# A change to a kernel

A Trainium2 kernel in Tile. Each change is traced through the code before it is run; then its result is given, and at the end why.

## The inputs

From the reference program:

~~~python
D_MODEL = 2048
BATCH = 1
SEQ = 512
DEPTH = 1
MIX_WIDTH = D_MODEL
ATTN_WIDTH = MIX_WIDTH // 2
LRU_WIDTH = MIX_WIDTH - ATTN_WIDTH
HEAD_DIM = 64
N_Q_HEADS = ATTN_WIDTH // HEAD_DIM
N_KV_HEADS = 4
Q_PER_KV = N_Q_HEADS // N_KV_HEADS
WINDOW = 128
BLOCK = 128
ROPE_THETA = 10000.0
LRU_BLOCK = 64
N_LRU_BLOCKS = LRU_WIDTH // LRU_BLOCK
CONV_WIDTH = 4
CONV_PAD_LEFT = 2
CONV_PAD_RIGHT = CONV_WIDTH - 1 - CONV_PAD_LEFT
LRU_C = 8.0
PEER_HEADS = 8
PEER_QDIM = 256
PEER_HALF = PEER_QDIM // 2
N_KEYS = 128
N_EXPERTS = N_KEYS * N_KEYS
PEER_TOPK = 16
PEER_CHUNK = 128
EPS = 1e-6
NEG = -1e30
Q_COLS = N_Q_HEADS * HEAD_DIM
KV_COLS = N_KV_HEADS * HEAD_DIM
IN_COLS = Q_COLS + 2 * KV_COLS + 2 * LRU_WIDTH
kernel_name = "hymba_swa_rglru_peer_encoder"
~~~

The reference program's inputs, by name, type and shape:

~~~text
x: float32 [1, 512, 2048]
g_mix: float32 [1, 2048]
w_in: float32 [1, 2048, 3584]
sink: float32 [1, 16]
conv_w: float32 [1, 4, 1024]
conv_b: float32 [1, 1024]
fwd_wa: float32 [1, 16, 64, 64]
fwd_ba: float32 [1, 1024]
fwd_wx: float32 [1, 16, 64, 64]
fwd_bx: float32 [1, 1024]
fwd_lam: float32 [1, 1024]
bwd_wa: float32 [1, 16, 64, 64]
bwd_ba: float32 [1, 1024]
bwd_wx: float32 [1, 16, 64, 64]
bwd_bx: float32 [1, 1024]
bwd_lam: float32 [1, 1024]
g_attn_out: float32 [1, 1024]
g_lru_out: float32 [1, 1024]
w_out: float32 [1, 2048, 2048]
g_ffn: float32 [1, 2048]
w_pq: float32 [1, 2048, 2048]
sub_k1: float32 [1, 8, 128, 128]
sub_k2: float32 [1, 8, 128, 128]
u_emb: float32 [1, 16384, 2048]
v_emb: float32 [1, 16384, 2048]
g_final: float32 [2048]
~~~

## The kernel

This version passes the check below. Parts that the changes do not touch are left out, as marked.

~~~python
from contextlib import ExitStack
import numpy as np
import concourse.bass as bass
import concourse.tile as tile
from concourse import mybir
from concourse._compat import with_exitstack
F32 = mybir.dt.float32
F32R = mybir.dt.float32r
I32 = mybir.dt.int32
U32 = mybir.dt.uint32
AF = mybir.ActivationFunctionType
ALU = mybir.AluOpType
AX = mybir.AxisListType
PSUM = bass.MemoryType.PSUM
DRAM = bass.MemoryType.DRAM
S = 512
D = 2048
KD = D // 128
NT = S // 128
EPS = 1e-6
NEG = -1e30
NQ = 16
NKV = 4
HD = 64
NH = 8
TOPK = 16
NSLOT = NH * TOPK
NBLK = 128
GRP = 4
NG = NBLK // GRP
DT = 3
DW = DT * 128
TB = 32
NTB = DW // TB
C_GMIX = 0
C_CW = 16
C_CB = 48
C_BA = 56
C_BX = 72
C_LAM = 88
C_GA = 104
C_GB = 112
NCOL = 120
# ... lines 44 to 67 left out
):
    nc = tc.nc
    V, A, P, T = nc.vector, nc.scalar, nc.gpsimd, nc.tensor
    def pool(name, bufs=1, side="left", **kw):
        es = ExitStack()
        p = es.enter_context(tc.tile_pool(name=name, bufs=bufs, side=side, reuse_waits="tile", **kw))
        ctx.callback(es.close)
        return p, es.close
    ctx.enter_context(tc.manual_schedule())
    const, _ = pool("const")
    rawp, _ = pool("raw", bufs=2)
    hip, _ = pool("hi", bufs=2)
    lop, _ = pool("lo", bufs=2)
    stat, _ = pool("stat", bufs=2)
    psA = ctx.enter_context(tc.tile_pool(name="psA", bufs=4, space=PSUM))
    psB = ctx.enter_context(tc.tile_pool(name="psB", bufs=2, space=PSUM))
    psC = ctx.enter_context(tc.tile_pool(name="psC", bufs=2, space=PSUM))
    dram = ctx.enter_context(tc.tile_pool(name="dram", bufs=1, space=DRAM))
    gd = dram.tile([128, NTB, NBLK, TB], F32, name="gd")
    id_sb = const.tile([128, 128], F32, name="id_sb")
    io_sb = const.tile([128, 128], F32, name="io_sb")
    eps_sb = const.tile([128, 1], F32, name="eps_sb")
    cols_sb = const.tile([128, NCOL], F32, name="cols_sb")
    def col(c):
        return cols_sb[:, c:c + 1]
    srcs = []
    w1_order = [0, 2]
    for ct in range(2, 8):
# ... lines 96 to 99 left out
    for c in (2, 0, 1):
        for kq in range(4):
            srcs.append((w2[c, kq], "p k c -> p (k c)"))
    for half in (1, 0):
        for c in range(4):
            for kq in range(2):
                srcs.append((w_out[c, 2 * half + kq], "p k c -> p (k c)"))
    for c in range(4):
        for kq in range(4):
            srcs.append((w_pq[c, kq], "p k c -> p (k c)"))
    vv = v_emb.rearrange("(g j e) (c n) -> g c e j n", j=GRP, e=128, n=512)
    def usrc(g):
        return [(u_t[g * GRP + j], None) for j in range(GRP)]
    def vsrc(g):
        return [(vv[g, c], "v") for c in range(4)]
    srcs += usrc(0) + usrc(1)
    for g in range(NG):
        srcs += vsrc(g)
        if g + 2 < NG:
            srcs += usrc(g + 2)
    N1 = 16
    st = {"next": 0, "split": 0, "n3": N1, "xp": None}
    parts = {}
    def split(i):
        src, how = srcs[i]
        raw = rawp.tile([128, D], F32, tag="raw", name="raw")
        if how == "v":
            nc.sync.dma_start(out=raw.rearrange("p (j n) -> p j n", j=GRP), in_=src)
        elif how is None:
            nc.sync.dma_start(out=raw, in_=src)
        else:
            nc.sync.dma_start(out=raw, in_=src.rearrange(how))
        extra = i < st["n3"] and i % 3 == 2
        hi = (st["xp"] if extra else hip).tile([128, D], F32R, tag="hi", name="hi")
        lo = (st["xp"] if extra else lop).tile([128, D], F32R, tag="lo", name="lo")
        A.copy(hi, raw)
        V.tensor_tensor(lo, raw, hi.bitcast(F32), op=ALU.subtract)
        parts[i] = (hi, lo)
    def ahead(n):
        while st["split"] < min(st["next"] + n, len(srcs)):
            split(st["split"])
            st["split"] += 1
    def take(n=2):
        ahead(3 if st["next"] + 2 < st["n3"] else n)
        i = st["next"]
        st["next"] += 1
        return parts.pop(i)
    def mm3(ps, ah, al, bh, bl, first, last):
        T.matmul(ps, ah, bh, start=first, stop=False)
        T.matmul(ps, ah, bl, start=False, stop=False)
        T.matmul(ps, al, bh, start=False, stop=last)
    def rstd_of(ssq, n, w=1):
        r = stat.tile([128, w], F32, tag=f"rstd{w}", name="rstd")
        A.activation(out=r, in_=ssq, func=AF.Sqrt, scale=1.0 / n, bias=eps_sb)
        V.reciprocal(out=r, in_=r)
        return r
    xgp, xg_close = pool("xg")
    ytl, ytl_close = pool("ytl", side="right")
# ... lines 158 to 160 left out
    xh = xgp.tile([128, KD, S], F32R, name="xh")
    xl = xgp.tile([128, KD, S], F32R, name="xl")
    ylh = ytl.tile([128, 8, S], F32R, name="ylh")
    yll = ytl.tile([128, 8, S], F32R, name="yll")
    rstd = const.tile([128, NT], F32, name="rstd")
    rstd8 = const.tile([128, NT], F32, name="rstd8")
    rstdb = const.tile([128, NT], F32, name="rstdb")
    rstda = const.tile([128, NT], F32, name="rstda")
    nc.sync.dma_start(out=cols_sb, in_=cols)
    V.memset(eps_sb, EPS)
    for u in range(4):
        raw = xsp.tile([128, D], F32, tag="xs", name="xs")
        nc.sync.dma_start(out=raw, in_=xt[u].rearrange("p k t -> p (k t)"))
        for kk in range(4):
# ... lines 175 to 184 left out
    P.dma_start(out=id_sb, in_=ident)
    P.dma_start(out=io_sb, in_=iota)
    ssq = stat.tile([128, NT], F32, name="ssq")
    for tt in range(NT):
        raw = xsp.tile([128, D], F32, tag="xs", name="xs")
        nc.sync.dma_start(out=raw, in_=x[tt * 128:(tt + 1) * 128, :])
        A.activation(out=raw, in_=raw, func=AF.Square, accum_out=ssq[:, tt:tt + 1])
    r4 = rstd_of(ssq, D, NT)
    V.tensor_copy(rstd, r4)
    V.tensor_scalar(out=rstd8, in0=r4, scalar1=HD ** -0.5, scalar2=None, op0=ALU.mult)
# ... lines 195 to 197 left out
    rbc = lru1.tile([128, S], F32, name="rbc")
    ones = lru1.tile([128, 128], F32, name="ones")
    sp2 = lru1.tile([128, 16], F32, name="sp2")
    sp4 = lru1.tile([128, 16], F32, name="sp4")
    hb = lru1.tile([128, 32], F32, name="hb")
    gwt = [lru1.tile([128, 4, 128], F32, name=f"gwt{i}") for i in range(2)]
    xrp = lru1.tile([128, S + 3], F32, name="xrp")
# ... lines 205 to 208 left out
    def load_gw(ct):
        t = gwt[ct % 2]
        P.dma_start(out=t[0:64, :, 0:64], in_=gw[ct, 0:64])
        P.dma_start(out=t[64:128, :, 64:128], in_=gw[ct, 64:128])
    load_gw(0)
    load_gw(1)
    V.tensor_scalar(out=hb, in0=cols_sb[:, C_BA:C_BA + 32], scalar1=0.5, scalar2=None, op0=ALU.mult)
    lam = cols_sb[:, C_LAM:C_LAM + 16]
    nl = lru2.tile([128, 16], F32, name="nl")
    sg = lru2.tile([128, 16], F32, name="sg")
    t1 = lru2.tile([128, 16], F32, name="t1")
    t2 = lru2.tile([128, 16], F32, name="t2")
    V.tensor_scalar(out=nl, in0=lam, scalar1=-1.0, scalar2=None, op0=ALU.mult)
    V.tensor_tensor(sg, lam, nl, op=ALU.min)
    A.activation(out=sg, in_=sg, func=AF.Sigmoid)
    V.tensor_scalar(out=t1, in0=sg, scalar1=-1.0, scalar2=2.0, op0=ALU.mult, op1=ALU.add)
    V.reciprocal(out=t1, in_=t1)
    V.tensor_tensor(t1, t1, sg, op=ALU.mult)
    V.tensor_tensor(t2, t1, t1, op=ALU.mult)
    V.tensor_scalar(out=sp2, in0=t2, scalar1=1.0 / 17, scalar2=None, op0=ALU.mult)
    for n in (15, 13, 11, 9, 7, 5, 3):
        V.scalar_tensor_tensor(out=sp2, in0=sp2, scalar=1.0 / n, in1=t2, op0=ALU.add, op1=ALU.mult)
    V.scalar_tensor_tensor(out=sp2, in0=sp2, scalar=1.0, in1=t1, op0=ALU.add, op1=ALU.mult)
    V.tensor_scalar(out=nl, in0=nl, scalar1=0.0, scalar2=None, op0=ALU.max)
    V.scalar_tensor_tensor(out=sp2, in0=sp2, scalar=2.0, in1=nl, op0=ALU.mult, op1=ALU.add)
    V.tensor_scalar(out=sp2, in0=sp2, scalar1=2.0, scalar2=None, op0=ALU.mult)
    V.tensor_scalar(out=sp4, in0=sp2, scalar1=-2.0, scalar2=None, op0=ALU.mult)
    def proj_cm(pp=psB, tag="B"):
        hi, lo = take()
        ps = pp.tile([128, S], F32, tag=tag, name="ps_cm")
        for k in range(KD):
            c = slice(k * 128, (k + 1) * 128)
            mm3(ps, hi[:, c], lo[:, c], xh[:, k, :], xl[:, k, :], k == 0, k == KD - 1)
        return ps
    ps_y = psC.tile([128, NT], F32, tag="C", name="ps_y")
    cvs, gls, gpss, seqs, hs, pend = {}, {}, {}, {}, {}, []
    def lru_conv(ct, ps):
        V.tensor_tensor(xrp[:, 2:2 + S], ps, rbc, op=ALU.mult)
        cv = lru2.tile([128, S], F32, tag="cv", name="cv", bufs=2)
        V.tensor_scalar(out=cv, in0=xrp[:, 0:S], scalar1=col(C_CW + ct), scalar2=col(C_CB + ct),
                        op0=ALU.mult, op1=ALU.add)
        for j in range(1, 4):
            V.scalar_tensor_tensor(out=cv, in0=xrp[:, j:j + S], scalar=col(C_CW + 8 * j + ct),
                                   in1=cv, op0=ALU.mult, op1=ALU.add)
        cvs[ct] = cv
    def lru_gates(ct):
        gps = []
        for g in range(4):
            p = psA.tile([128, S], F32, tag="A", name=f"ps_gate{g}")
            T.matmul(p, gwt[ct % 2][:, g, :], cvs[ct], start=True, stop=True)
            gps.append(p)
        gpss[ct] = gps
        if ct + 2 < 8:
            load_gw(ct + 2)
    def lru_act(ct):
        gps = gpss.pop(ct)
        q = []
        for d in range(2):
            c = 8 * d + ct
            e = lru2.tile([128, S], F32, tag=f"e{d}", name=f"e{d}")
            ti = lru2.tile([128, S], F32, tag=f"i{d}", name=f"i{d}")
            A.activation(out=e, in_=gps[2 * d], func=AF.Tanh, scale=0.5, bias=hb[:, c:c + 1])
            A.activation(out=ti, in_=gps[2 * d + 1], func=AF.Tanh, scale=0.5, bias=hb[:, 16 + c:17 + c])
            q.append([e, ti])
        for d in range(2):
            c = 8 * d + ct
            s = lru2.tile([128, S], F32, tag=f"s{d}", name=f"s{d}")
            A.activation(out=s, in_=q[d][0], func=AF.Tanh, scale=sp2[:, c:c + 1], bias=sp2[:, c:c + 1])
            q[d].append(s)
        for d in range(2):
            c = 8 * d + ct
            e = q[d][0]
            A.activation(out=e, in_=e, func=AF.Exp, scale=sp4[:, c:c + 1], bias=sp4[:, c:c + 1])
        for d in range(2):
            w = lru2.tile([128, S], F32, tag=f"w{d}", name=f"w{d}")
            A.activation(out=w, in_=q[d][2], func=AF.Sqrt)
            q[d].append(w)
        seqs[ct] = q
    def lru_scan(ct):
        q = seqs.pop(ct)
        cv = cvs.pop(ct)
        for e, ti, s, w in q:
            V.scalar_tensor_tensor(out=s, in0=e, scalar=1.0, in1=s, op0=ALU.add, op1=ALU.mult)
        for e, ti, s, w in q:
            V.scalar_tensor_tensor(out=w, in0=e, scalar=1.0, in1=w, op0=ALU.add, op1=ALU.mult)
        for e, ti, s, w in q:
            V.scalar_tensor_tensor(out=ti, in0=ti, scalar=1.0, in1=cv, op0=ALU.add, op1=ALU.mult)
        for e, ti, s, w in q:
            V.tensor_scalar(out=s, in0=s, scalar1=-1.0, scalar2=1.0, op0=ALU.mult, op1=ALU.add)
        for e, ti, s, w in q:
            V.scalar_tensor_tensor(out=w, in0=w, scalar=0.5, in1=ti, op0=ALU.mult, op1=ALU.mult)
        for d, (e, ti, s, w) in enumerate(q):
            sl = (slice(None), slice(None, None, -1)) if d else (slice(None), slice(None))
            V.tensor_tensor_scan(out=e[sl], data0=s[sl], data1=w[sl], initial=0.0, op0=ALU.mult, op1=ALU.add)
        h = lru2.tile([128, S], F32, tag="h", name="h", bufs=2)
        V.tensor_tensor(h, q[0][0], q[1][0], op=ALU.add)
        hs[ct] = h
    def lru_gelu(ct):
        A.activation(out=gls[ct], in_=gls[ct], func=AF.Gelu_apprx_tanh)
    def lru_out(ct):
        y, gl = hs.pop(ct), gls.pop(ct)
        V.tensor_tensor(y, y, gl, op=ALU.mult)
        ysq = lru2.tile([128, S], F32, tag="ysq", name="ysq")
        P.tensor_tensor(ysq, y, y, op=ALU.mult)
        A.activation(out=ylh[:, ct, :], in_=y, func=AF.Copy, scale=col(C_GB + ct))
        V.scalar_tensor_tensor(out=yll[:, ct, :], in0=y, scalar=col(C_GB + ct),
                               in1=ylh[:, ct, :].bitcast(F32), op0=ALU.mult, op1=ALU.subtract)
        pend.append((ct, ysq))
    def y_ssq(ct, ysq):
        for tt in range(NT):
            T.matmul(ps_y[:, tt:tt + 1], ysq[:, tt * 128:(tt + 1) * 128], ones[:, 0:1],
                     start=(ct == 0 and tt == 0), stop=(ct == 7 and tt == NT - 1))
    def gate_in(ct, ps):
        gl = lru2.tile([128, S], F32, tag="gl", name="gl", bufs=2)
        V.tensor_tensor(gl, ps, rbc, op=ALU.mult)
        gls[ct] = gl
    def flush_ssq():
        while pend:
            y_ssq(*pend.pop(0))
    ps_0 = proj_cm(psA, "A")
    ps_1 = proj_cm(psA, "A")
    ps_g = proj_cm()
    ps_rb = psC.tile([128, S], F32, tag="C", name="ps_rb")
    for tt in range(NT):
        rb = lru2.tile([128, 128], F32, tag="rb", name="rb", bufs=2)
        V.tensor_scalar(out=rb, in0=ones, scalar1=rstd[:, tt:tt + 1], scalar2=None, op0=ALU.mult)
        T.matmul(ps_rb[:, tt * 128:(tt + 1) * 128], rb, id_sb, start=True, stop=True)
    V.tensor_copy(rbc, ps_rb)
    lru_conv(0, ps_0)
    lru_gates(0)
    lru_act(0)
    lru_conv(1, ps_1)
    gate_in(0, ps_g)
    lru_scan(0)
    for ct in range(2, 9):
        if ct < 8:
            ps_r = proj_cm()
        else:
            ps_g = proj_cm()
        flush_ssq()
        lru_gates(ct - 1)
        lru_gelu(ct - 2)
        lru_act(ct - 1)
        if ct < 8:
# ... lines 353 to 358 left out
    def piece(c_units, lh, ll, outer=None):
        ps = [psA.tile([128, 512], F32, tag="A", name=f"ps_p{tt}") for tt in range(NT)]
        nk = 4 * c_units
        for kq in range(c_units):
            hi, lo = take()
            todo = [(kk, tt) for kk in range(4) for tt in range(NT)]
            if kq == 0 and outer:
                todo = [(kk, tt) for tt in outer for kk in range(4)]
            for kk, tt in todo:
                k = 4 * kq + kk
                c = slice(kk * 512, (kk + 1) * 512)
                mm3(ps[tt], lh(k, tt), ll(k, tt), hi[:, c], lo[:, c], k == 0, k == nk - 1)
            yield kq, ps
    def xsl(t):
        return lambda k, tt: t[:, k, tt * 128:(tt + 1) * 128]
    gen = piece(4, xsl(xh), xsl(xl))
    next(gen)
    lru_out(7)
    next(gen)
    flush_ssq()
    next(gen)
    ssqb = stat.tile([128, NT], F32, name="ssqb")
    V.tensor_copy(ssqb, ps_y)
    rb4 = rstd_of(ssqb, 1024, NT)
    V.tensor_copy(rstdb, rb4)
    lru2_close()
    lru1_close()
# ... lines 386 to 388 left out
    qT = qkp.tile([128, 8, S], F32, name="qT")
    kT = qkp.tile([128, NKV, S], F32, name="kT")
    vt = qkp.tile([128, NT, NKV * HD], F32, name="vt")
    rope_sb = qkp.tile([128, 2, NT, 32], F32, name="rope_sb")
    mask_sb = qkp.tile([128, 384], F32, name="mask_sb")
    sink_sb = qkp.tile([128, NQ], F32, name="sink_sb")
    P.dma_start(out=rope_sb, in_=rope)
    P.dma_start(out=mask_sb, in_=mask)
    P.dma_start(out=sink_sb, in_=sink.to_broadcast([128, NQ]))
    def do_rope(src, nh, tt, dst):
        def bc(i):
            return rope_sb[:, i, tt, :].unsqueeze(1).to_broadcast([128, nh, 32])
        s4 = src.rearrange("p (h two d) -> p h two d", two=2, d=32)
        x1, x2 = s4[:, :, 0, :], s4[:, :, 1, :]
        a = rop.tile([128, nh, 32], F32, tag="ra", name="ra")
        b = rop.tile([128, nh, 32], F32, tag="rb", name="rb")
        V.tensor_tensor(a, x1, bc(0), op=ALU.mult)
        P.tensor_tensor(b, x2, bc(1), op=ALU.mult)
        V.tensor_tensor(dst[:, :, 0:32], a, b, op=ALU.subtract)
        a2 = rop.tile([128, nh, 32], F32, tag="ra", name="ra2")
        b2 = rop.tile([128, nh, 32], F32, tag="rb", name="rb2_")
        V.tensor_tensor(a2, x2, bc(0), op=ALU.mult)
        P.tensor_tensor(b2, x1, bc(1), op=ALU.mult)
        V.tensor_tensor(dst[:, :, 32:64], a2, b2, op=ALU.add)
    def transposes(src, n, dst):
        pt = psC.tile([128, 512], F32, tag="C", name="pt")
        for j in range(n):
            T.transpose(pt[:, j * 128:(j + 1) * 128], src[:, j * 128:(j + 1) * 128], id_sb)
        A.copy(dst, pt[:, 0:n * 128].rearrange("p (j t) -> p j t", j=n))
    def k_evac(tt, ps):
        s = rop.tile([128, 512], F32, tag="st", name="st_k", bufs=4)
        A.activation(out=s[:, 0:256], in_=ps[:, 0:256], func=AF.Copy, scale=rstd[:, tt:tt + 1])
        A.activation(out=vt[:, tt, :], in_=ps[:, 256:512], func=AF.Copy, scale=rstd[:, tt:tt + 1])
        def rest():
            o = rop.tile([128, NKV, 2, HD], F32, tag="ro", name="ro_k")
            do_rope(s[:, 0:256], NKV, tt, o[:, :, 0, :])
            P.tensor_copy(o[:, :, 1, :], o[:, :, 0, :])
            return lambda: transposes(o.rearrange("p a b c -> p (a b c)"), 4, kT[:, :, tt * 128:(tt + 1) * 128])
        return rest
    def q_evac(c, tt, ps):
        s = rop.tile([128, 512], F32, tag="st", name="st_q", bufs=4)
        A.activation(out=s, in_=ps, func=AF.Copy, scale=rstd8[:, tt:tt + 1])
        def rest():
            o = rop.tile([128, 8, HD], F32, tag="ro", name="ro_q")
            do_rope(s, 8, tt, o)
            return lambda: transposes(o.rearrange("p a b -> p (a b)"), 4,
                                      qT[:, 4 * c:4 * c + 4, tt * 128:(tt + 1) * 128])
        return rest
    _, ps = next(gen)
    todo = [k_evac(tt, ps[tt]) for tt in range(NT)]
    for c in (0, 1):
        gen = piece(4, xsl(xh), xsl(xl))
        late = []
        for kq, ps in gen:
            for f in late:
                f()
            late = []
            if todo:
                late.append(todo.pop(0)())
        for f in late:
            f()
# ... lines 450 to 453 left out
    xg_close()
    x2p, _ = pool("x2")
    yta, yta_close = pool("yta")
    att, att_close = pool("att", bufs=2, side="right")
    att1, att1_close = pool("att1", bufs=1, side="right")
    x2 = x2p.tile([128, NT, D], F32, name="x2")
    yah = yta.tile([128, 8, S], F32R, name="yah")
    yal = yta.tile([128, 8, S], F32R, name="yal")
    P.dma_start(out=x2, in_=x.rearrange("(t p) d -> p t d", p=128))
    y_cur = {}
    ssqa = stat.tile([128, NT], F32, name="ssqa")
    def att_scores(n, pr):
        k0, k1 = max(n - 1, 0), min(n + 1, NT - 1)
        nk = (k1 - k0 + 1) * 128
        s = att.tile([128, 2, 384], F32, tag="s", name="s_att", bufs=4)
        for hh in range(2):
            ps = psB.tile([128, 512], F32, tag="B", name="ps_s")
            pl = slice(hh * 64, hh * 64 + 64)
            T.matmul(ps[:, 0:nk], qT[pl, pr, n * 128:(n + 1) * 128],
                     kT[pl, pr // 2, k0 * 128:k0 * 128 + nk], start=True, stop=True)
            mo = (k0 - n + 1) * 128
            V.tensor_tensor(s[:, hh, 0:nk], ps[:, 0:nk], mask_sb[:, mo:mo + nk], op=ALU.add)
        m = att.tile([128, 2], F32, tag="m", name="m_att", bufs=4)
        es = att.tile([128, 2], F32, tag="es", name="es", bufs=4)
        skv = sink_sb[:, 2 * pr:2 * pr + 2]
        V.tensor_reduce(out=m, in_=s[:, :, 0:nk], op=ALU.max, axis=AX.X)
        V.tensor_tensor(m, m, skv, op=ALU.max)
        V.tensor_tensor(es, skv, m, op=ALU.subtract)
        V.tensor_scalar(out=m, in0=m, scalar1=-1.0, scalar2=None, op0=ALU.mult)
        return dict(n=n, pr=pr, s=s, m=m, es=es, k0=k0, nk=nk)
    def att_exp(f):
        s, m, es, nk = f["s"], f["m"], f["es"], f["nk"]
        den = att.tile([128, 2], F32, tag="den", name="den", bufs=4)
        A.activation(out=es, in_=es, func=AF.Exp)
        for hh in range(2):
            A.activation(out=s[:, hh, 0:nk], in_=s[:, hh, 0:nk], func=AF.Exp, bias=m[:, hh:hh + 1],
                         accum_out=den[:, hh:hh + 1])
        f["den"] = den
    def att_tr(f):
        s, nk = f["s"], f["nk"]
        nb = nk // 128
        f["p"] = []
        for hh in range(2):
            pt = psC.tile([128, 512], F32, tag="C", name="pt_att")
            for b in range(nb):
                T.transpose(pt[:, b * 128:(b + 1) * 128], s[:, hh, b * 128:(b + 1) * 128], id_sb)
            p = att.tile([128, 384], F32, tag=f"p{hh}", name=f"p{hh}")
            A.copy(p[:, 0:nk], pt[:, 0:nk])
            f["p"].append(p)
    def att_pv(f):
        n, pr, den, es, k0, nb = f["n"], f["pr"], f["den"], f["es"], f["k0"], f["nk"] // 128
        ps = psB.tile([128, 512], F32, tag="B", name="ps_o")
        kv = pr // 2
        for hh in range(2):
            for b in range(nb):
                T.matmul(ps[:, hh * 64:hh * 64 + 64], f["p"][hh][:, b * 128:(b + 1) * 128],
                         vt[:, k0 + b, kv * 64:kv * 64 + 64], start=(b == 0), stop=(b == nb - 1))
        V.tensor_tensor(den, den, es, op=ALU.add)
        V.reciprocal(out=den, in_=den)
        if pr == 0:
            y_cur[n] = att1.tile([128, 8, 2, HD], F32, tag="ya", name="y_att")
        V.tensor_tensor(y_cur[n][:, pr], ps[:, 0:128].rearrange("p (a b) -> p a b", a=2),
                        den.unsqueeze(2).to_broadcast([128, 2, HD]), op=ALU.mult)
    def att_out(n):
        y = y_cur.pop(n).rearrange("p a b c -> p (a b c)")
        jk = att1.tile([128, 1024], F32, tag="jk", name="jk")
        A.activation(out=jk, in_=y, func=AF.Square, accum_out=ssqa[:, n:n + 1])
        for q in range(2):
            pt = psC.tile([128, 512], F32, tag="C", name="pt_y")
            for j in range(4):
                T.transpose(pt[:, j * 128:(j + 1) * 128], y[:, (4 * q + j) * 128:(4 * q + j + 1) * 128], id_sb)
            for j in range(4):
                k = 4 * q + j
                pj = pt[:, j * 128:(j + 1) * 128]
                d = slice(n * 128, (n + 1) * 128)
                A.activation(out=yah[:, k, d], in_=pj, func=AF.Copy, scale=col(C_GA + k))
                V.scalar_tensor_tensor(out=yal[:, k, d], in0=pj, scalar=col(C_GA + k),
                                       in1=yah[:, k, d].bitcast(F32), op0=ALU.mult, op1=ALU.subtract)
    def att_gen():
        prev = []
        for n in range(NT):
            for pr in range(8):
                f = att_scores(n, pr)
                prev.append(f)
                yield
                if len(prev) > 3:
                    g = prev.pop(0)
                    att_pv(g)
                    if g["pr"] == 7:
                        att_out(g["n"])
                yield
                if len(prev) > 2:
                    att_tr(prev[-3])
                att_exp(f)
                yield
        att_pv(prev[0])
        att_tr(prev[1])
        yield
        att_tr(prev[2])
        att_pv(prev[1])
        yield
        att_pv(prev[2])
        yield
        att_out(NT - 1)
    def add_piece(c, ps, r):
        for tt in range(NT):
            d = x2[:, tt, c * 512:(c + 1) * 512]
            V.scalar_tensor_tensor(out=d, in0=ps[tt], scalar=r[:, tt:tt + 1], in1=d, op0=ALU.mult, op1=ALU.add)
    ag = att_gen()
    for c in range(4):
        ps = [psA.tile([128, 512], F32, tag="A", name=f"ps_l{tt}") for tt in range(NT)]
        for kq in range(2):
            hi, lo = take()
            for kk in range(4):
                k = 4 * kq + kk
                cc = slice(kk * 512, (kk + 1) * 512)
                for tt in range(NT):
                    d = slice(tt * 128, (tt + 1) * 128)
                    mm3(ps[tt], ylh[:, k, d], yll[:, k, d], hi[:, cc], lo[:, cc], k == 0, k == 7)
                    if k == 7 and tt == NT - 1:
                        add_piece(c, ps, rstdb)
                    if tt < 3:
                        next(ag, None)
    for _ in ag:
        pass
    ra4 = rstd_of(ssqa, 1024, NT)
    V.tensor_copy(rstda, ra4)
    att1_close()
    att_close()
    qk_close()
    ytl_close()
    xnp, _ = pool("xn", side="right")
    H1 = xnp.tile([128, KD, DW], F32R, name="H1")
    L1 = xnp.tile([128, KD, DW], F32R, name="L1")
    xn0 = xnp.tile([128, D], F32, name="xn0")
    uap, _ = pool("ua", bufs=GRP, side="right")
    gbp, gb_close = pool("gb", side="right")
    gbc = gbp.tile([128, D], F32, name="gbc")
    P.dma_start(out=gbc, in_=g_ffn.to_broadcast([128, D]))
    sq4 = gbp.tile([128, NT, 4], F32, name="sq4")
    jk4 = gbp.tile([128, 512], F32, name="jk4")
    def sq_piece(c, tt):
        A.activation(out=jk4, in_=x2[:, tt, c * 512:(c + 1) * 512], func=AF.Square, accum_out=sq4[:, tt, c:c + 1])
    def add_tile(c, tt, p, r):
        d = x2[:, tt, c * 512:(c + 1) * 512]
        V.scalar_tensor_tensor(out=d, in0=p, scalar=r[:, tt:tt + 1], in1=d, op0=ALU.mult, op1=ALU.add)
        sq_piece(c, tt)
    def norm_tile(tt):
        xn = xn0 if tt == 0 else gbp.tile([128, D], F32, tag="xn", name="xn")
        sq = stat.tile([128, 1], F32, tag="sqx", name="sqx")
        V.tensor_reduce(out=sq, in_=sq4[:, tt, :], op=ALU.add, axis=AX.X)
        r = rstd_of(sq, D)
        V.scalar_tensor_tensor(out=xn, in0=x2[:, tt, :], scalar=r, in1=gbc, op0=ALU.mult, op1=ALU.mult)
        return xn
    def xnt_tile(tt, xn):
        for q in range(4):
            pt = psC.tile([128, 512], F32, tag="C", name="pt_x")
            for j in range(4):
                T.transpose(pt[:, j * 128:(j + 1) * 128], xn[:, (4 * q + j) * 128:(4 * q + j + 1) * 128], id_sb)
            if tt == 0:
                hd, ld = H0[:, 4 * q:4 * q + 4, :], L0[:, 4 * q:4 * q + 4, :]
            else:
                d = slice((tt - 1) * 128, tt * 128)
                hd, ld = H1[:, 4 * q:4 * q + 4, d], L1[:, 4 * q:4 * q + 4, d]
            p3 = pt.rearrange("p (j t) -> p j t", j=4)
            A.copy(hd, p3)
            V.tensor_tensor(ld, p3, hd.bitcast(F32), op=ALU.subtract)
    for c in range(3):
        for kq, ps in piece(2, xsl(yah), xsl(yal)):
            pass
        for tt in range(NT):
            add_tile(c, tt, ps[tt], rstda)
    un = [take(), take(1)]
    order = (1, 2, 3, 0)
    done = []
    for tt in order:
        p = psA.tile([128, 512], F32, tag="A", name=f"ps_z{tt}")
        d = slice(tt * 128, (tt + 1) * 128)
        for k in range(8):
            hi, lo = un[k // 4]
            cc = slice((k % 4) * 512, (k % 4 + 1) * 512)
            mm3(p, yah[:, k, d], yal[:, k, d], hi[:, cc], lo[:, cc], k == 0, k == 7)
        add_tile(3, tt, p, rstda)
        if done:
            xnt_tile(*done.pop(0))
        done.append((tt, norm_tile(tt)))
    yta_close()
    lst, _ = pool("lst")
    ga1p, _ = pool("ga1", bufs=GRP)
    lst2, lst2_close = pool("lst2")
    h0p, h0_close = pool("h0")
    idx = lst.tile([128, NSLOT], I32, name="idx")
    gate0 = lst.tile([128, NSLOT], F32, name="gate0")
    i1f = lst2.tile([128, NT, NSLOT], F32, name="i1f")
    i2f = lst2.tile([128, NT, NSLOT], F32, name="i2f")
    gts = lst2.tile([128, NT, NSLOT], F32, name="gts")
    H0 = h0p.tile([128, KD, 128], F32R, name="H0")
    L0 = h0p.tile([128, KD, 128], F32R, name="L0")
    xnt_tile(*done.pop(0))
    gb_close()
    def xh_of(t0, t1):
        return lambda k, tt: t0[:, k, :] if tt == 0 else t1[:, k, (tt - 1) * 128:tt * 128]
    rt1, rt1_close = pool("rt1")
    rt2, rt2_close = pool("rt2", bufs=2)
    sk_sb = rt1.tile([128, 16, 128], F32, name="sk_sb")
    P.dma_start(out=sk_sb, in_=sk)
    io16 = io_sb[:, 0:16].unsqueeze(1).to_broadcast([128, 32, 16])
    def route_pe(c, tt, q):
        qt = rt1.tile([128, 4, 128], F32, tag="qt", name="qt")
        transposes(q, 4, qt)
        ps = psB.tile([128, 512], F32, tag="B", name="ps_sc")
        for j in range(4):
            T.matmul(ps[:, j * 128:(j + 1) * 128], qt[:, j, :], sk_sb[:, 4 * c + j, :], start=True, stop=True)
        sc = rt2.tile([128, 4, 128], F32, tag="sc", name="sc")
        A.copy(sc.rearrange("p a b -> p (a b)"), ps)
        return sc
    def top16(srcs_):
        for src, val, ind in srcs_:
            V.max(out=val[:, 0:8], in_=src)
        for src, val, ind in srcs_:
            V.max_index(out=ind[:, 0:8], in_max=val[:, 0:8], in_values=src)
        for src, val, ind in srcs_:
            V.match_replace(out=src, in_to_replace=val[:, 0:8], in_values=src, imm_value=-3.0e38)
        for src, val, ind in srcs_:
            V.max(out=val[:, 8:16], in_=src)
        for src, val, ind in srcs_:
            V.max_index(out=ind[:, 8:16], in_max=val[:, 8:16], in_values=src)
    late = []
    def resolve1():
        for d, eq, tf, s in late:
            V.tensor_scalar(out=eq, in0=eq, scalar1=0.0, scalar2=None, op0=ALU.is_equal)
            for h in range(2):
                P.tensor_tensor(eq[:, 16 * h:16 * h + 16, :], eq[:, 16 * h:16 * h + 16, :],
                                tf[:, 2 * h + s, :].unsqueeze(1).to_broadcast([128, 16, 16]), op=ALU.mult)
    def resolve2():
        for d, eq, tf, s in late:
            V.tensor_reduce(out=d, in_=eq, op=ALU.add, axis=AX.X)
        late.clear()
    def route_dve(c, tt, sc):
        resolve1()
        tv = rt2.tile([128, 4, 16], F32, tag="tv", name="tv")
        ti = rt2.tile([128, 4, 16], U32, tag="ti", name="ti")
        tf = rt2.tile([128, 4, 16], F32, tag="tf", name="tf")
        top16([(sc[:, j, :], tv[:, j, :], ti[:, j, :]) for j in range(4)])
        V.tensor_copy(tf, ti)
        cand = rt1.tile([128, 2, 256], F32, tag="cand", name="cand")
        v4 = tv.rearrange("p (h s) k -> p h s k", s=2)
        for h in range(2):
            V.tensor_tensor(cand[:, h, :].rearrange("p (a b) -> p a b", a=16),
                            v4[:, h, 0, :].unsqueeze(2).to_broadcast([128, 16, 16]),
                            v4[:, h, 1, :].unsqueeze(1).to_broadcast([128, 16, 16]), op=ALU.add)
        pos = rt2.tile([128, 2, 16], U32, tag="pos", name="pos")
        h0 = 2 * c * 16
        top16([(cand[:, h, :], gts[:, tt, h0 + 16 * h:h0 + 16 * h + 16], pos[:, h, :]) for h in range(2)])
        pa = rt2.tile([128, 2, 32], U32, tag="pa", name="pa")
        pf = rt2.tile([128, 2, 32], F32, tag="pf", name="pf")
        pos2 = pos.rearrange("p a b -> p (a b)")
        V.tensor_scalar(out=pa[:, 0, :], in0=pos2, scalar1=4, scalar2=None, op0=ALU.logical_shift_right)
        V.tensor_scalar(out=pa[:, 1, :], in0=pos2, scalar1=15, scalar2=None, op0=ALU.bitwise_and)
        resolve2()
        V.tensor_copy(pf, pa)
        for s, dst in ((0, i1f), (1, i2f)):
            eq = rt1.tile([128, 32, 16], F32, tag=f"eq{s}", name="eq")
            P.tensor_tensor(eq, pf[:, s, :].unsqueeze(2).to_broadcast([128, 32, 16]), io16, op=ALU.subtract)
            late.append((dst[:, tt, h0:h0 + 32], eq, tf, s))
    queue = []
    def route_step():
        if queue:
            f = queue.pop(0)
            sc = route_pe(*f)
            route_dve(f[0], f[1], sc)
    for c in range(4):
        for kq, ps in piece(4, xh_of(H0, H1), xh_of(L0, L1), order if c == 0 else None):
            if kq < 3:
                route_step()
        qs = []
        for tt in range(NT):
            if tt == 3:
                route_step()
            q = rt1.tile([128, 512], F32, tag=f"q{tt}", name=f"q{tt}")
            A.copy(q, ps[tt])
            qs.append((c, tt, q))
        queue += qs
    def softmax_gates():
        g3 = gts.rearrange("p t (h k) -> p (t h) k", h=NH)
        n = NT * NH
        sm = rt1.tile([128, n], F32, name="sm")
        V.tensor_reduce(out=sm, in_=g3, op=ALU.max, axis=AX.X)
        V.tensor_tensor(g3, g3, sm.unsqueeze(2).to_broadcast([128, n, TOPK]), op=ALU.subtract)
        A.activation(out=gts, in_=gts, func=AF.Exp)
        V.tensor_reduce(out=sm, in_=g3, op=ALU.add, axis=AX.X)
        V.reciprocal(out=sm, in_=sm)
        V.tensor_tensor(g3, g3, sm.unsqueeze(2).to_broadcast([128, n, TOPK]), op=ALU.mult)
    def u_block(b):
        hi, lo = take()
        ps = psB.tile([128, 512], F32, tag="B", name="ps_u")
        for k in range(KD):
            c = slice(k * 128, (k + 1) * 128)
            mm3(ps[:, 0:DW], hi[:, c], lo[:, c], H1[:, k, :], L1[:, k, :], k == 0, k == KD - 1)
        return ps
    acts = {}
    def gelu_block(b, ps):
        p = ga1p if b // GRP == 1 else uap
        ga = p.tile([128, DW], F32, tag="ga", name="ga")
        A.activation(out=ga, in_=ps[:, 0:DW], func=AF.Gelu_apprx_tanh)
        acts[b] = ga
    for j in range(GRP):
        ps = u_block(j)
        route_step()
        gelu_block(j, ps)
    resolve1()
    for j in range(2):
        ps = u_block(GRP + j)
        gelu_block(GRP + j, ps)
    resolve2()
    softmax_gates()
    V.tensor_copy(gate0, gts[:, 0, :])
    ef = rt1.tile([128, NSLOT], F32, name="ef")
    V.scalar_tensor_tensor(out=ef, in0=i1f[:, 0, :], scalar=128.0, in1=i2f[:, 0, :], op0=ALU.mult, op1=ALU.add)
    V.tensor_copy(idx, ef)
    rt2_close()
    rt1_close()
    h0_close()
    gsp, gs_close = pool("gst", bufs=2)
    oh, oh_close = pool("oh", bufs=2)
    NB = 4
    def g_lists(tt):
        lt = oh.tile([128, 3, 128], F32, tag="lt", name="lt")
        pt = psC.tile([128, 512], F32, tag="C", name="pt_l")
        for j, src in enumerate((i1f, i2f, gts)):
            T.transpose(pt[:, j * 128:(j + 1) * 128], src[:, tt, :], id_sb)
        A.copy(lt.rearrange("p a b -> p (a b)"), pt[:, 0:384])
        return lt
    def g_onehot(lt, ta, n):
        B = oh.tile([128, NB, 128], F32, tag="B", name="ohB", bufs=5)
        P.tensor_tensor(B, io_sb.unsqueeze(1).to_broadcast([128, NB, 128]),
                        lt[:, 1, ta:ta + NB].unsqueeze(2).to_broadcast([128, NB, 128]), op=ALU.subtract)
        if n % 3 == 2:
            V.tensor_scalar(out=B, in0=B, scalar1=0.0, scalar2=None, op0=ALU.is_equal)
        else:
            A.activation(out=B, in_=B, func=AF.Abs)
            A.activation(out=B, in_=B, func=AF.Relu, scale=-1.0, bias=1.0)
        return B
    def g_tokens():
        lts = {}
        steps = [(tt, t) for tt in range(1, NT) for t in range(0, 128, NB)]
        ready = []
        def ahead_onehot(n):
            while len(ready) < 3 and n + len(ready) < len(steps):
                m = n + len(ready)
                tt, ta = steps[m]
                if tt not in lts:
                    lts[tt] = g_lists(tt)
                ready.append(g_onehot(lts[tt], ta, m))
        evac = []
        def flush_evac():
            while evac:
                stg, o, ps, dst = evac.pop(0)
                A.copy(stg[:, :, o:o + NB], ps.rearrange("p t i -> p i t"))
                if dst is not None:
                    nc.sync.dma_start(out=dst, in_=stg)
        for n, (tt, ta) in enumerate(steps):
            ahead_onehot(n)
            lt, B = lts[tt], ready.pop(0)
            if ta % TB == 0:
                stg = gsp.tile([128, NBLK, TB], F32, tag="stg", name="stg")
            ps = psC.tile([128, NB, 128], F32, tag="C", name="ps_G")
            Ao = oh.tile([128, NB, 128], F32, tag="A", name="ohA")
            for t in range(NB):
                tk = ta + t
                V.tensor_scalar(out=Ao[:, t, :], in0=io_sb, scalar1=lt[:, 0, tk:tk + 1],
                                scalar2=lt[:, 2, tk:tk + 1], op0=ALU.is_equal, op1=ALU.mult)
                T.matmul(ps[:, t, :], B[:, t, :], Ao[:, t, :], start=True, stop=True)
            flush_evac()
            last = (ta + NB) % TB == 0
            evac.append((stg, ta % TB, ps, gd[:, (tt - 1) * (128 // TB) + ta // TB] if last else None))
            yield
        flush_evac()
    gt_gen = g_tokens()
    nstep = DW // NB
    for j in range(2):
        for _ in range(nstep // 3):
            next(gt_gen, None)
        ps = u_block(GRP + 2 + j)
        gelu_block(GRP + 2 + j, ps)
    for _ in gt_gen:
        pass
    oh_close()
    gs_close()
    lst2_close()
    wp, w_close = pool("w", bufs=2)
    gat, gat_close = pool("gat", bufs=3, side="right")
    sml, sml_close = pool("sml", bufs=2)
    def gather_gen():
        a_t, w_t = {}, {}
        def u_step(h, k):
            s = h * TOPK + k
            if k == 0:
                a_t[h] = sml.tile([128, TOPK], F32, tag="act", name="act")
            g = gat.tile([128, D], F32, tag="gat", name="gu")
            P.indirect_dma_start(out=g, out_offset=None, in_=u_emb,
                                 in_offset=bass.IndirectOffsetOnAxis(ap=idx[:, s:s + 1], axis=0))
            V.scalar_tensor_tensor(out=g, in0=g, scalar=1.0, in1=xn0, op0=ALU.mult, op1=ALU.mult,
                                   accum_out=a_t[h][:, k:k + 1])
        def act_step(h):
            w = sml.tile([128, TOPK], F32, tag="w", name="w")
            A.activation(out=w, in_=a_t.pop(h), func=AF.Gelu_apprx_tanh)
            V.tensor_tensor(w, w, gate0[:, h * TOPK:(h + 1) * TOPK], op=ALU.mult)
            w_t[h] = w
        def v_step(h, k):
            s = h * TOPK + k
            g = gat.tile([128, D], F32, tag="gat", name="gv")
            P.indirect_dma_start(out=g, out_offset=None, in_=v_emb,
                                 in_offset=bass.IndirectOffsetOnAxis(ap=idx[:, s:s + 1], axis=0))
            V.scalar_tensor_tensor(out=x2[:, 0, :], in0=g, scalar=w_t[h][:, k:k + 1], in1=x2[:, 0, :],
                                   op0=ALU.mult, op1=ALU.add)
        for h in range(NH + 1):
            for k in range(TOPK):
                if h < NH:
                    u_step(h, k)
                    yield
                if h > 0:
                    v_step(h - 1, k)
# ... lines 877 to 880 left out
    def load_g(g):
        t = wp.tile([128, NTB, GRP, TB], F32, tag="G", name="G", bufs=1)
        nc.sync.dma_start(out=t, in_=gd[:, :, g * GRP:(g + 1) * GRP, :])
        return t
    def weigh(b, G, Wh, Wl):
        j = b % GRP
        ga = acts.pop(b)
        V.tensor_tensor(ga.rearrange("p (a t) -> p a t", t=TB), ga.rearrange("p (a t) -> p a t", t=TB),
                        G[:, :, j, :], op=ALU.mult)
        A.copy(Wh[:, j, :], ga)
        V.tensor_tensor(Wl[:, j, :], ga, Wh[:, j, :].bitcast(F32), op=ALU.subtract)
    def new_w():
        Wh = wp.tile([128, GRP, DW], F32R, tag="Wh", name="Wh")
        Wl = wp.tile([128, GRP, DW], F32R, tag="Wl", name="Wl")
        return Wh, Wl
    def v_unit(c, W):
        Wh, Wl = W
        hi, lo = take()
        ps = []
        for tt in range(DT):
            if tt < 2:
                ps.append(psA.tile([128, 512], F32, tag="A", name="ps_v"))
            else:
                ps.append(psC.tile([128, 512], F32, tag="C", name="ps_v2"))
# ... lines 905 to 910 left out
    def v_add(c, ps):
        for tt in range(DT):
            d = x2[:, tt + 1, c * 512:(c + 1) * 512]
            V.tensor_tensor(d, ps[tt], d, op=ALU.add)
    def tick():
        next(gg, None)
    Ws = {}
    def weigh_group(g):
        G = load_g(g)
        Ws[g] = new_w()
        for j in range(GRP):
            weigh(g * GRP + j, G, *Ws[g])
    weigh_group(0)
    weigh_group(1)
    for g in range(NG):
        W = Ws.pop(g)
        n2 = g + 2 < NG
        for c in range(4):
# ... lines 929 to 933 left out
            if c == 1 and n2:
                G = load_g(g + 2)
# ... lines 936 to 943 left out
    for _ in gg:
        pass
    gf = rawp.tile([128, D], F32, tag="raw", name="gf")
    P.dma_start(out=gf, in_=g_final.to_broadcast([128, D]))
    for tt in (0, 1, 2, 3):
        o = gat.tile([128, D], F32, tag="gat", name="o")
        sq = stat.tile([128, 1], F32, tag="sqx", name="sqf")
        A.activation(out=o, in_=x2[:, tt, :], func=AF.Square, accum_out=sq)
        r = rstd_of(sq, D)
        V.scalar_tensor_tensor(out=o, in0=x2[:, tt, :], scalar=r, in1=gf, op0=ALU.mult, op1=ALU.mult)
# ... lines 954 to 962 left out
    def cm(v):
        return v.reshape(-1, 128).T
# ... lines 965 to 968 left out
    ], axis=1)
# ... lines 970 to 972 left out
    def pieces(w):
        n = w.shape[1] // 512
        return w.reshape(4, 4, 128, n, 512).transpose(3, 0, 2, 1, 4)
# ... lines 976 to 997 left out
_INS = ["x", "xt", "cols", "w1", "w2", "gw", "sink", "w_out", "w_pq", "sk", "u_t", "u_emb", "v_emb",
        "g_ffn", "g_final", "ident", "iota", "rope", "mask"]
_OUTS = [((S, D), "float32")]
def kernel(**inputs):
# ... lines 1002 to 1006 left out
    for name in _INS:
        a = lay[name]
        arrays[f"in_{name}_dram"] = a
        args.append(nc.dram_tensor(f"in_{name}_dram", a.shape, mybir.dt.from_np(a.dtype), kind="ExternalInput").ap())
    for i, (shape, dtype) in enumerate(_OUTS):
        dt = mybir.dt.from_np(np.dtype(dtype))
        args.append(nc.dram_tensor(f"out_{i}_dram", shape, dt, kind="ExternalOutput").ap())
# ... lines 1014 to 1018 left out
~~~

## The check

Each version is built for the chip and then run in the instruction-level simulator with its race detector on. The run must end, and the outputs must be finite and agree with the reference within bounds. A version can fail by a data race, a semaphore race, a deadlock, NaN or inf, wrong values, a read of memory that it has not written, or a refusal by the build. The simulator fills memory that was never written with NaN and refuses most reads of bytes that still belong to an earlier tile. Tile gives a tile its slot at its first write; tiles of one tag take their slots in the order in which the code first writes them, while other ready work may be reordered; a deadlock over slots is found when the kernel is built.

## Change 1, to the kernel above

~~~diff
--- before.py
+++ after.py
@@ -118,6 +118,9 @@
         if g + 2 < NG:
             srcs += usrc(g + 2)
     N1 = 16
+    U_P3 = 16 + 12
+    U_P5 = U_P3 + 16
+    on_pool = set(range(U_P3, U_P3 + 8)) | set(range(U_P5 + 1, U_P5 + 16, 2))
     st = {"next": 0, "split": 0, "n3": N1, "xp": None}
     parts = {}
     def split(i):
@@ -133,7 +136,7 @@
         hi = (st["xp"] if extra else hip).tile([128, D], F32R, tag="hi", name="hi")
         lo = (st["xp"] if extra else lop).tile([128, D], F32R, tag="lo", name="lo")
         A.copy(hi, raw)
-        V.tensor_tensor(lo, raw, hi.bitcast(F32), op=ALU.subtract)
+        (P if i in on_pool else V).tensor_tensor(lo, raw, hi.bitcast(F32), op=ALU.subtract)
         parts[i] = (hi, lo)
     def ahead(n):
         while st["split"] < min(st["next"] + n, len(srcs)):
@@ -341,12 +344,12 @@
     gate_in(0, ps_g)
     lru_scan(0)
     for ct in range(2, 9):
+        lru_gates(ct - 1)
         if ct < 8:
             ps_r = proj_cm()
         else:
             ps_g = proj_cm()
         flush_ssq()
-        lru_gates(ct - 1)
         lru_gelu(ct - 2)
         lru_act(ct - 1)
         if ct < 8:
@@ -365,6 +368,8 @@
             if kq == 0 and outer:
                 todo = [(kk, tt) for tt in outer for kk in range(4)]
             for kk, tt in todo:
+                if kq == 0 and outer and kk == 0:
+                    piece_hook(tt)
                 k = 4 * kq + kk
                 c = slice(kk * 512, (kk + 1) * 512)
                 mm3(ps[tt], lh(k, tt), ll(k, tt), hi[:, c], lo[:, c], k == 0, k == nk - 1)
@@ -462,6 +467,7 @@
     P.dma_start(out=x2, in_=x.rearrange("(t p) d -> p t d", p=128))
     y_cur = {}
     ssqa = stat.tile([128, NT], F32, name="ssqa")
+    ssqh = stat.tile([128, NT, 2], F32, name="ssqh")
     def att_scores(n, pr):
         k0, k1 = max(n - 1, 0), min(n + 1, NT - 1)
         nk = (k1 - k0 + 1) * 128
@@ -516,21 +522,24 @@
                         den.unsqueeze(2).to_broadcast([128, 2, HD]), op=ALU.mult)
     def att_out(n):
         y = y_cur.pop(n).rearrange("p a b c -> p (a b c)")
-        jk = att1.tile([128, 1024], F32, tag="jk", name="jk")
-        A.activation(out=jk, in_=y, func=AF.Square, accum_out=ssqa[:, n:n + 1])
         for q in range(2):
-            pt = psC.tile([128, 512], F32, tag="C", name="pt_y")
-            for j in range(4):
-                T.transpose(pt[:, j * 128:(j + 1) * 128], y[:, (4 * q + j) * 128:(4 * q + j + 1) * 128], id_sb)
-            for j in range(4):
-                k = 4 * q + j
-                pj = pt[:, j * 128:(j + 1) * 128]
-                d = slice(n * 128, (n + 1) * 128)
-                A.activation(out=yah[:, k, d], in_=pj, func=AF.Copy, scale=col(C_GA + k))
-                V.scalar_tensor_tensor(out=yal[:, k, d], in0=pj, scalar=col(C_GA + k),
-                                       in1=yah[:, k, d].bitcast(F32), op0=ALU.mult, op1=ALU.subtract)
+            jk = att1.tile([128, 512], F32, tag="jk", name="jk")
+            A.activation(out=jk, in_=y[:, q * 512:(q + 1) * 512], func=AF.Square, accum_out=ssqh[:, n, q:q + 1])
+        return n, y
+    def att_yt(n, y, q):
+        pt = psC.tile([128, 512], F32, tag="C", name="pt_y")
+        for j in range(4):
+            T.transpose(pt[:, j * 128:(j + 1) * 128], y[:, (4 * q + j) * 128:(4 * q + j + 1) * 128], id_sb)
+        yt = att1.tile([128, 4, 128], F32, tag="yt", name="yt")
+        V.tensor_tensor(yt, pt.rearrange("p (j t) -> p j t", j=4),
+                        cols_sb[:, C_GA + 4 * q:C_GA + 4 * q + 4].unsqueeze(2).to_broadcast([128, 4, 128]),
+                        op=ALU.mult)
+        d = (slice(None), slice(4 * q, 4 * q + 4), slice(n * 128, (n + 1) * 128))
+        A.copy(yah[d], yt)
+        P.tensor_tensor(yal[d], yt, yah[d].bitcast(F32), op=ALU.subtract)
     def att_gen():
         prev = []
+        outs = []
         for n in range(NT):
             for pr in range(8):
                 f = att_scores(n, pr)
@@ -540,12 +549,16 @@
                     g = prev.pop(0)
                     att_pv(g)
                     if g["pr"] == 7:
-                        att_out(g["n"])
+                        o = att_out(g["n"])
+                        outs = [(*o, 0), (*o, 1)]
                 yield
                 if len(prev) > 2:
                     att_tr(prev[-3])
                 att_exp(f)
                 yield
+                while outs:
+                    att_yt(*outs.pop(0))
+                    yield
         att_pv(prev[0])
         att_tr(prev[1])
         yield
@@ -553,12 +566,14 @@
         att_pv(prev[1])
         yield
         att_pv(prev[2])
+        o = att_out(NT - 1)
         yield
-        att_out(NT - 1)
-    def add_piece(c, ps, r):
-        for tt in range(NT):
-            d = x2[:, tt, c * 512:(c + 1) * 512]
-            V.scalar_tensor_tensor(out=d, in0=ps[tt], scalar=r[:, tt:tt + 1], in1=d, op0=ALU.mult, op1=ALU.add)
+        att_yt(*o, 0)
+        yield
+        att_yt(*o, 1)
+    def add_tile0(c, tt, p, r):
+        d = x2[:, tt, c * 512:(c + 1) * 512]
+        V.scalar_tensor_tensor(out=d, in0=p, scalar=r[:, tt:tt + 1], in1=d, op0=ALU.mult, op1=ALU.add)
     ag = att_gen()
     for c in range(4):
         ps = [psA.tile([128, 512], F32, tag="A", name=f"ps_l{tt}") for tt in range(NT)]
@@ -570,12 +585,13 @@
                 for tt in range(NT):
                     d = slice(tt * 128, (tt + 1) * 128)
                     mm3(ps[tt], ylh[:, k, d], yll[:, k, d], hi[:, cc], lo[:, cc], k == 0, k == 7)
-                    if k == 7 and tt == NT - 1:
-                        add_piece(c, ps, rstdb)
+                    if k == 7:
+                        add_tile0(c, tt, ps[tt], rstdb)
                     if tt < 3:
                         next(ag, None)
     for _ in ag:
         pass
+    V.tensor_reduce(out=ssqa, in_=ssqh, op=ALU.add, axis=AX.X)
     ra4 = rstd_of(ssqa, 1024, NT)
     V.tensor_copy(rstda, ra4)
     att1_close()
@@ -599,11 +615,14 @@
         V.scalar_tensor_tensor(out=d, in0=p, scalar=r[:, tt:tt + 1], in1=d, op0=ALU.mult, op1=ALU.add)
         sq_piece(c, tt)
     def norm_tile(tt):
-        xn = xn0 if tt == 0 else gbp.tile([128, D], F32, tag="xn", name="xn")
+        xn = xn0 if tt == 0 else gbp.tile([128, D], F32, tag="xn", name="xn", bufs=2)
         sq = stat.tile([128, 1], F32, tag="sqx", name="sqx")
         V.tensor_reduce(out=sq, in_=sq4[:, tt, :], op=ALU.add, axis=AX.X)
         r = rstd_of(sq, D)
-        V.scalar_tensor_tensor(out=xn, in0=x2[:, tt, :], scalar=r, in1=gbc, op0=ALU.mult, op1=ALU.mult)
+        for q in range(2):
+            h = slice(q * 1024, (q + 1) * 1024)
+            V.scalar_tensor_tensor(out=xn[:, h], in0=x2[:, tt, h], scalar=r, in1=gbc[:, h],
+                                   op0=ALU.mult, op1=ALU.mult)
         return xn
     def xnt_tile(tt, xn):
         for q in range(4):
@@ -634,7 +653,7 @@
             cc = slice((k % 4) * 512, (k % 4 + 1) * 512)
             mm3(p, yah[:, k, d], yal[:, k, d], hi[:, cc], lo[:, cc], k == 0, k == 7)
         add_tile(3, tt, p, rstda)
-        if done:
+        if len(done) > 1:
             xnt_tile(*done.pop(0))
         done.append((tt, norm_tile(tt)))
     yta_close()
@@ -649,10 +668,14 @@
     gts = lst2.tile([128, NT, NSLOT], F32, name="gts")
     H0 = h0p.tile([128, KD, 128], F32R, name="H0")
     L0 = h0p.tile([128, KD, 128], F32R, name="L0")
-    xnt_tile(*done.pop(0))
-    gb_close()
+    def piece_hook(tt):
+        while done and done[0][0] in order[:order.index(tt) + 1]:
+            xnt_tile(*done.pop(0))
     def xh_of(t0, t1):
         return lambda k, tt: t0[:, k, :] if tt == 0 else t1[:, k, (tt - 1) * 128:tt * 128]
+    pieces0 = piece(4, xh_of(H0, H1), xh_of(L0, L1), order)
+    next(pieces0)
+    gb_close()
     rt1, rt1_close = pool("rt1")
     rt2, rt2_close = pool("rt2", bufs=2)
     sk_sb = rt1.tile([128, 16, 128], F32, name="sk_sb")
@@ -723,7 +746,8 @@
             sc = route_pe(*f)
             route_dve(f[0], f[1], sc)
     for c in range(4):
-        for kq, ps in piece(4, xh_of(H0, H1), xh_of(L0, L1), order if c == 0 else None):
+        pc = pieces0 if c == 0 else piece(4, xh_of(H0, H1), xh_of(L0, L1))
+        for kq, ps in pc:
             if kq < 3:
                 route_step()
         qs = []
@@ -762,11 +786,12 @@
         route_step()
         gelu_block(j, ps)
     resolve1()
-    for j in range(2):
-        ps = u_block(GRP + j)
-        gelu_block(GRP + j, ps)
+    ps = u_block(GRP)
+    gelu_block(GRP, ps)
     resolve2()
     softmax_gates()
+    ps = u_block(GRP + 1)
+    gelu_block(GRP + 1, ps)
     V.tensor_copy(gate0, gts[:, 0, :])
     ef = rt1.tile([128, NSLOT], F32, name="ef")
     V.scalar_tensor_tensor(out=ef, in0=i1f[:, 0, :], scalar=128.0, in1=i2f[:, 0, :], op0=ALU.mult, op1=ALU.add)
@@ -785,7 +810,7 @@
         A.copy(lt.rearrange("p a b -> p (a b)"), pt[:, 0:384])
         return lt
     def g_onehot(lt, ta, n):
-        B = oh.tile([128, NB, 128], F32, tag="B", name="ohB", bufs=5)
+        B = oh.tile([128, NB, 128], F32, tag="B", name="ohB", bufs=4)
         P.tensor_tensor(B, io_sb.unsqueeze(1).to_broadcast([128, NB, 128]),
                         lt[:, 1, ta:ta + NB].unsqueeze(2).to_broadcast([128, NB, 128]), op=ALU.subtract)
         if n % 3 == 2:
@@ -817,8 +842,8 @@
             lt, B = lts[tt], ready.pop(0)
             if ta % TB == 0:
                 stg = gsp.tile([128, NBLK, TB], F32, tag="stg", name="stg")
-            ps = psC.tile([128, NB, 128], F32, tag="C", name="ps_G")
-            Ao = oh.tile([128, NB, 128], F32, tag="A", name="ohA")
+            ps = psA.tile([128, NB, 128], F32, tag="A", name="ps_G")
+            Ao = oh.tile([128, NB, 128], F32, tag="A", name="ohA", bufs=3)
             for t in range(NB):
                 tk = ta + t
                 V.tensor_scalar(out=Ao[:, t, :], in0=io_sb, scalar1=lt[:, 0, tk:tk + 1],
@@ -830,14 +855,11 @@
             yield
         flush_evac()
     gt_gen = g_tokens()
-    nstep = DW // NB
-    for j in range(2):
-        for _ in range(nstep // 3):
-            next(gt_gen, None)
-        ps = u_block(GRP + 2 + j)
-        gelu_block(GRP + 2 + j, ps)
     for _ in gt_gen:
         pass
+    for j in range(2, GRP):
+        ps = u_block(GRP + j)
+        gelu_block(GRP + j, ps)
     oh_close()
     gs_close()
     lst2_close()
~~~

### Trace

1. Hunks in order.
- `on_pool`: the subtract that writes `lo` moves to GpSimd for some units.
- LRU loop: `lru_gates(ct - 1)` precedes `proj_cm()`; psA tag A, `gwt`, `cvs`.
- `piece`: `piece_hook(tt)` under `outer`.
- Attention: `ssqh` [128,4,2], half-width `jk`, new `yt`, `att_yt` (psC, `yah`, `yal`), extra yields.
- `add_tile0`: per-tile evacuation of psA.
- `norm_tile`: `xn` gets bufs=2 and is written in two halves; `len(done) > 1`.
- `pieces0`: started before `gb_close()`.
- `softmax_gates` goes between two `u_block` calls.
- ohB 5 to 4, ohA to 3, `ps_G` from psC to psA; u blocks 6 and 7 after all of `g_tokens`.

2. `on_pool`. With `N1 = 16` units of w1, 3*4 = 12 of w2 and 16 of w_out, U_P3 = 28 and U_P5 = 44. The sets are 28..35 and 45,47..59. Even a shifted index would only change the engine. Operands `raw`, `hi.bitcast(F32)` and `lo` are all SBUF; the Trainium skill bars GpSimd from PSUM only. The hi copy is emitted before the subtract, and Tile makes the cross-engine wait. Each element stays on its own partition, so the Q7 cores' lack of mutual ordering is not exposed.

3. Can the GpSimd queue block itself? Unit 28 is split at the take of unit 27, and its `lo` slot waits for matmuls of unit 26. The x2 DMA on P waits for the earlier xh matmuls; unit 29 comes after it. Rope work on P waits on earlier evacuations, VectorE rope work and the rope load. Every such wait points to an instruction emitted earlier, so no cycle forms.

4. LRU gates. At ct=2, `lru_gates(1)` reads `cvs[1]`, made by the printed `lru_conv(1, ps_1)`. The four psA tiles replace those of gates(0), whose reader `lru_act(0)` is already emitted. At ct=5, gates(4) needs cv 4; its conv sits in lines 353 to 358, left out, but that tail precedes this point both before and after the move, with only `proj_cm`, `flush_ssq` between. At ct=8, gates(7) likewise follows the tail of trip 7, and `load_gw` is skipped. Gates(1) reloads `gwt[1]` through load_gw(3) after its own matmuls, a tracked WAR. Neither `proj_cm` nor `flush_ssq` writes `cvs` or `gwt`.

5. Attention output. Does the next `ya` tile (bufs=1) take its slot while y is still to be transposed? Token tile 0, pr=7 gets `att_pv` at n=1, pr=2. In that same trip, after `att_exp`, `while outs` emits `att_yt` for q=0 and q=1. The next `att_pv`, pr=0 of n=1, comes in trip pr=3, so the last read of y is emitted first. For n=3, `att_out` follows `att_pv(prev[2])` and both `att_yt` calls end the generator.

6. `yt` has one slot: q=1 writes it after `A.copy(yah[d], yt)` and the P subtract of q=0 are emitted. In `V.tensor_tensor(yt, pt..., cols_sb...)` only pt is in PSUM, within the one-PSUM-input rule. psC has two slots; each pt is consumed right after its four transposes. The broadcast takes columns 104..107 and 108..111, matching k=4q+j. The P subtract reads SBUF.

7. `ssqh`: eight accumulators, n 0..3 and q 0..1, are all written before `V.tensor_reduce(out=ssqa, in_=ssqh...)`, since `for _ in ag: pass` drains the generator first. The X reduction gives [128,4], each n over 1024 columns. Extra yields beyond the 96 `next` calls are absorbed by that drain.

8. `add_tile0` reads ps[tt] after that tile's k=7 matmul with last=True. The following matmuls write another tile, hence another bank. The next c reuses psA after tracked reads.

9. `norm_tile` and `done`, order (1,2,3,0). tt=1 appends; tt=2 sees length 1 and appends; tt=3 emits xnt_tile(1), then norm_tile(3) takes xn slot 0, whose transposes are already emitted; tt=0 emits xnt_tile(2) and uses xn0. `done` is [3, 0]. No H0 is touched yet, so its later creation is safe.

10. `pieces0`. `piece_hook` is bound before `next(pieces0)`. Hook(1) and hook(2): 3 is not in order[:1] or order[:2]. Hook(3) runs xnt_tile(3), hook(0) runs xnt_tile(0), each at kk=0 before its tile's matmuls. H1 for 1 and 2 came in step 9. All hooks end before the first yield and `gb_close()`. The four psA tiles replace `ps_z`, each read by `add_tile` already. `take()` splits units 44 and 45 into slots of `un`, whose matmuls precede on TensorE.

11. For c=0 the loop resumes at kq=1. The skipped `route_step` would find an empty queue; 16 entries still drain, four in each of c=1,2,3 and four in the u blocks.

12. Space, at the peak before `yta_close()`. Left: constants about 1664, stat about 448, raw/hi/lo 49152, x2 32768, yta 32768, sum 116800. Right: H1 and L1 49152, xn0 8192, ua 6144, gb 8192+64+2048+16384 = 26688, sum 90176. Total 206976 against about 212992 usable: 6016 bytes left. The left-out pools around lines 158 and 386 are taken as closed, as the side stacks require. Afterwards lst 1024, ga1 6144, lst2 6144, h0 16384 make 29696, under yta's 32768. att1 trades 2 KiB of jk for yt; oh trades one B for one A.

13. Softmax order: `resolve2()` still precedes `softmax_gates()`, which precedes gate0 and `ef`; rt pools close later. Block 5 uses ga1 and psB only.

14. `g_tokens`. At n=0 three B tiles are made; at n=48 one new B joins two ready, so three live against four slots; the last trips make none. Ao's readers are emitted in the same trip. `ps_G` at n is evacuated at n+1, at most two of psA's four slots live; ScalarE reads a different bank from the one being written. The final `flush_evac` handles n=95. Blocks 6 and 7 take the next units in unchanged order and fill acts before weigh; gd writes precede `load_g`.

15. No fault appears. The riskiest new access is xnt_tile(3) and xnt_tile(0) inside the running piece, closed by `if kq == 0 and outer and kk == 0: piece_hook(tt)` ahead of the matmul and by `gb_close()` after `next(pieces0)`. The space margin is the next worry, with 6016 bytes to spare. The forecast is a pass.

Verdict before the run: it passes the check (chance of passing: 84 in 100).

### Result

The version passed the check.

## Why change 1 passed

A near version deadlocked:

~~~text
DeadlockException: Deadlock detected!
Tile y_att_3073 (needed by I-3074, InstTensorTensor from kernel.py::521) is waiting for a slot of tag 'ya' of pool 'att1' (bufs=1); all of that tag's slots are held by y_att_2668.
Tile ps_s_3122 (needed by I-3123, InstMatmult from kernel.py::478) is waiting for a slot of tag 'B' of pool 'psB' (bufs=2); all of that tag's slots are held by ps_o_3064, ps_s_3119.
Tile raw_3729 (needed by I-3730, InstDMACopy from kernel.py::134) is waiting for a slot of tag 'raw' (without tag= or offset=, a tile's tag is its name) of pool 'raw' (bufs=2); all of that tag's slots are held by raw_3307, raw_3521.
[cut]
~~~

From that version to this one:

~~~diff
--- before.py
+++ after.py
@@ -556,8 +556,8 @@
                     att_tr(prev[-3])
                 att_exp(f)
-                if outs and g["pr"] != 7:
+                yield
+                while outs:
+                    att_yt(*outs.pop(0))
                     yield
-                    att_yt(*outs.pop(0))
-                yield
         att_pv(prev[0])
         att_tr(prev[1])
~~~

The likeliest break was the single `ya` slot: `y_cur[n] = att1.tile([128, 8, 2, HD], F32, tag="ya", ...)` sits in `att1`, with `bufs=1`, while the transposes of the old y were moved out of `att_out` into `att_yt`. `att_pv` runs three trips late, so n=0, pr=7 is finished in trip n=1, pr=2, and the next tile's first write (`if pr == 0:`) comes in trip pr=3. Now `while outs:` with `att_yt(*outs.pop(0))` emits both halves at the end of trip pr=2, before that write.

The near version had `if outs and g["pr"] != 7:`, which skips trip pr=2, and took one half per trip afterwards. Both halves then followed `att_pv` for n=1, pr=0. The message shows this: y_att_3073, needed by I-3074, waits for `ya`, held by y_att_2668. The write that reads ps_o_3064 is thus stuck and keeps a psB slot; ps_s_3122 waits for psB. Likely the q=1 transposes stand behind those score matmuls on TensorE, closing the cycle. raw_3729 waits as a consequence.

The rule, from the message and the code: with one slot, all reads of the old tile must be emitted where they do not wait on the new tile's first write. The chip is not run.

The trace in hindsight. Step 5 decided it: pr=2 as the trip that emits both `att_yt` calls and pr=3 as the next `att_pv` with pr=0 recount correctly.

Step 13 is false in "uses ga1 and psB only": `u_block` also calls `take()` and reads H1 and L1; none of these is in the closed rt pools.

Other counts hold: 96 `next` calls, units 28 and 44, 16 queue entries, 206976 bytes and 6016 left from the listed pools. Steps 12 and 15 are false in taking that stage for the peak: in `g_tokens`, with `gst` (32768 bytes) and `oh` (17408) open beside `lst`, `ga1` and `lst2`, the printed pools sum to 211008 bytes and leave 1984. The change adds only the 64 bytes of `ssqh` to that stage. Step 4 rested on lines 353 to 358, step 12 on pools taken as closed. The pass settles for the build and simulator the space, the conv order and the GpSimd queue.

To carry over. When a change defers the reads of a tile whose tag has one slot, find the trip in which the next tile of that tag is first written and check that every deferred read is emitted before it.
